# A change to a kernel

A Trainium2 kernel in raw Bass. Each change is traced through the code before it is run; then its result is given, and at the end why.

## The inputs

From the reference program:

~~~python
D_MODEL = 1024
BATCH = 1
SEQ = 512
DEPTH = 2
N_MIXERS = 4
HEAD_DIM = 64
ROPE_THETA = 500000.0
ROT_DIM = HEAD_DIM // 4
Q_BLOCK = 128
A_HEADS = 16
A_KV_HEADS = 4
A_WINDOW = 128
B_HEADS = 16
B_Q_RANK = 384
B_KV_RANK = 256
B_NOPE = 64
B_ROPE = 32
B_V = 64
C_HEADS = 16
C_KV_HEADS = 4
C_CMP_LEN = 32
C_CMP_STRIDE = 16
C_CMP_HIDDEN = 128
C_SEL_LEN = 64
C_N_SEL = 16
C_WINDOW = 512
D_HEADS = 8
D_SUB = 64
M_GROUPS = 4
M_PER_GROUP = 8
M_EXPERTS = M_GROUPS * M_PER_GROUP
M_TOPK = 2
M_HIDDEN = 512
LN_EPS = 1e-5
RMS_EPS = 1e-6
CTX_LEN = 256
GRID_W = 64
EPS = 1e-6
NEG_INF = -1e30
GLA_HEADS = 6
GLA_DK = 32
GLA_DV = 64
GLA_LOWRANK = 16
GLA_TAU = 16.0
GLA_CHUNK = 16
ROPE_BASE = 10000.0
SC_WIDTH = 256
SC_GROUPS = 4
NA_HEADS = 6
NA_DH = 64
NA_WIN_ROWS = 8
NA_WIN_COLS = 16
FFN_DIM = 2816
GLA_QK = GLA_HEADS * GLA_DK
GLA_V = GLA_HEADS * GLA_DV
NA_W = NA_HEADS * NA_DH
MIX_WIDTH = GLA_V + SC_WIDTH + NA_W
_drawn_inputs = setup_inputs
def setup_inputs(seed=0):
    out = dict(first_inputs(seed))
    for name, value in second_inputs(seed + 1).items():
        if name != "x":
            out[name + "_2"] = value
    return out
def setup_inputs(seed=0):
    import zlib
    import numpy as np
    out = dict(_drawn_inputs(seed))
    spreads = {}
    factors = {'a_sinks': 6.532,
     'b_q_norm': 8.0,
     'b_kv_norm': 7.293,
     'gla_wg2_fw_2': 2.717,
     'gla_bg_fw_2': 8.0,
     'gla_wg2_bw_2': 2.858,
     'gla_bg_bw_2': 8.0,
     'gla_norm_g_2': 6.408,
     'sc_conv_b_2': 8.0,
     'na_rpb_2': 64.0,
     'ffn_conv_b_2': 7.059,
     'norm_ffn_g_2': 2.954}
    for name, (base, spread) in spreads.items():
        noise = np.random.default_rng([zlib.crc32(name.encode()), seed]).standard_normal(out[name].shape)
        drawn = base * np.exp(spread * noise) if base else spread * noise
        out[name] = jnp.asarray(drawn.astype(out[name].dtype))
    for name, factor in factors.items():
        out[name] = (out[name] * factor).astype(out[name].dtype)
    return out
~~~

## The kernel

This version passes the check below. Parts that the changes do not touch are left out, as marked.

~~~python
import math
from contextlib import ExitStack
import numpy as np
import concourse.bass as bass
from concourse import mybir
F32 = mybir.dt.float32
F32R = mybir.dt.float32r
I32 = mybir.dt.int32
ALU = mybir.AluOpType
ACT = mybir.ActivationFunctionType
AX_X = mybir.AxisListType.X
P = 128
DM = 1024
KD = DM // P
# ... lines 15 to 19 left out
BANK = 512
# ... lines 21 to 30 left out
GROUPS, PER_GROUP, EXPERTS, HID = 4, 8, 32, 512
SENTINEL = 1 << 20
CAP = P // 2
ROUNDS = T // CAP
PAIRS = EXPERTS // 2
# ... lines 36 to 83 left out
    at, cols = {}, 0
    for name, a in parts.items():
        at[name] = (cols, a.shape[1])
        cols += a.shape[1]
    return at, np.concatenate([a.astype(np.float32) for a in parts.values()], 1)
# ... lines 89 to 91 left out
    def done(self, ins):
        self.n += 1
        ins.then_inc(self.sem, 1)
        self.eng.wait_ge(self.sem, self.n)
class Program:
# ... lines 97 to 116 left out
    def load(self, name, pairs):
        nc, sem = self.nc, self.Sems(self, name)
        loaded_sp, loaded_act = sem("loaded_sp"), sem("loaded_act")
        with nc.Block() as block:
            @block.sync
            def _(sp):
                for dst, src in pairs[0::2]:
                    sp.dma_start(dst, src).then_inc(loaded_sp, 16)
                sp.wait_ge(loaded_sp, 16 * len(pairs[0::2]))
            @block.scalar
            def _(act):
                for dst, src in pairs[1::2]:
                    act.dma_start(dst, src).then_inc(loaded_act, 16)
                if len(pairs) > 1:
                    act.wait_ge(loaded_act, 16 * len(pairs[1::2]))
        self.end(sem)
    def transpose(self, name, groups):
        nc, sem = self.nc, self.Sems(self, name)
        turned, out_v, out_a = sem("turned"), sem("out_v"), sem("out_a")
        banks = 8
        ident = self.const("ident")
        def psum_of(g):
            srcs, dst, _, _ = groups[g]
            w = srcs[0].shape[1]
            return self.ps[0:w, g % banks, 0:sum(s.shape[0] for s in srcs)]
        with nc.Block() as block:
            @block.tensor
            def _(pe):
                for g, (srcs, dst, _, _) in enumerate(groups):
                    if g >= banks:
                        pe.wait_ge(out_a if g % 2 else out_v, (g - banks) // 2 + 1)
                    at = 0
                    for s in srcs:
                        n = s.shape[0]
                        ins = pe.transpose(psum_of(g)[:, at:at + n], s, ident[0:n, 0:n])
                        at += n
                    ins.then_inc(turned, 1)
            @block.vector
            def _(dve):
                for g in range(0, len(groups), 2):
                    srcs, dst, scale, bias = groups[g]
                    dve.wait_ge(turned, g + 1)
                    if scale is None:
                        dve.tensor_copy(dst, psum_of(g)).then_inc(out_v, 1)
                    elif bias is None:
                        dve.tensor_scalar(dst, psum_of(g), scale, None, ALU.mult).then_inc(out_v, 1)
                    else:
                        dve.tensor_scalar(dst, psum_of(g), scale, bias, ALU.mult, ALU.add).then_inc(out_v, 1)
            @block.scalar
            def _(act):
                for g in range(1, len(groups), 2):
                    srcs, dst, scale, bias = groups[g]
                    act.wait_ge(turned, g + 1)
                    if scale is None:
                        act.copy(dst, psum_of(g)).then_inc(out_a, 1)
                    elif bias is None:
                        act.activation(dst, psum_of(g), ACT.Copy, scale=scale).then_inc(out_a, 1)
                    else:
                        act.activation(dst, psum_of(g), ACT.Identity, bias=bias, scale=scale).then_inc(out_a, 1)
        self.end(sem)
# ... lines 177 to 181 left out
        banks = 8
# ... lines 183 to 269 left out
        R, S, banks = 4, 2, 8
        ntok = X.shape[2]
        raw_in = [sem(f"raw_in{r}") for r in range(R)]
        high, low, used = sem("high"), sem("low"), sem("used")
# ... lines 274 to 276 left out
        WS = [self.sbuf(ctx, n, [P, S, BANK], F32R) for n in ("w_high", "w_low")]
        XS = [self.sbuf(ctx, n, [P, S, ntok], F32R) for n in ("x_high", "x_low")]
# ... lines 279 to 284 left out
        turn = [sum(1 for h in range(g) if by_act[h] == by_act[g]) for g in range(len(jobs))]
# ... lines 286 to 288 left out
        def tiles(eng, tile, between=None):
# ... lines 290 to 386 left out
    def attention(self, name, units, dk, dv=DH):
# ... lines 388 to 397 left out
        ident = self.const("ident")
        U = len(units)
        LAG = 3
        nk = [sum(k.shape[1] for k in u[1]) for u in units]
        S = [self.ps[:, 0:2, :].rearrange("p b n -> p (b n)"), self.ps[:, 2:4, :].rearrange("p b n -> p (b n)")]
        TP = self.ps[:, 4:6, :].rearrange("p b n -> p (b n)")
        O = [self.ps[:, 6, 0:dv], self.ps[:, 7, 0:dv]]
        with nc.Block() as block:
            @block.tensor
            def _(pe):
                def scores(u):
                    if u >= 2:
                        pe.wait_ge(masked, u - 1)
                    at = 0
# ... lines 412 to 416 left out
                def turn(u):
# ... lines 418 to 443 left out
            def _(dve):
# ... lines 445 to 455 left out
                for u in range(U):
# ... lines 457 to 460 left out
                    mask, at = units[u][2], 0
# ... lines 462 to 485 left out
            def _(act):
# ... lines 487 to 502 left out
                for u in range(U):
# ... lines 504 to 506 left out
                    act.copy(pT[:, u % 2, 0:nk[u]], TP[:, 0:nk[u]]).then_inc(turned_out, 1)
# ... lines 508 to 511 left out
    def norm(self, name, tiles, kind, eps, loads=()):
# ... lines 513 to 524 left out
        with nc.Block() as block:
# ... lines 526 to 531 left out
            def _(dve):
                order = Order(dve, step)
                order.done(dve.memset(eps_t[:, :], eps))
                for i, (src, dst, gain, bias) in enumerate(tiles):
                    for c, (a, b) in enumerate(pieces[i]):
                        ins_ = dve.bn_stats(bn[:, i, 6 * c:6 * c + 6], src[:, a:b])
                    order.done(ins_)
                for i in range(n):
                    ins_ = dve.bn_aggr(mv[:, i, 0:2], bn[:, i, 0:6 * len(pieces[i])])
# ... lines 541 to 546 left out
                dve.sem_inc(stats, 1)
# ... lines 548 to 552 left out
                dve.sem_inc(scales, 1)
                if loads:
                    dve.wait_ge(loaded, 16 * len(loads))
# ... lines 556 to 578 left out
            def _(pool):
                if biases:
                    pool.wait_ge(loaded, 16 * len(loads))
# ... lines 582 to 609 left out
    def transpose_rows(self, name, X, tiles, XT, scale=None, bias=None, at=0):
# ... lines 611 to 619 left out
    def window_layer(self):
        ins, H = self.ins, self.H
        with ExitStack() as outer:
            O = self.sbuf(outer, "o_rows", [P, NT, DM])
            with ExitStack() as ctx:
# ... lines 625 to 645 left out
                KT = self.sbuf(ctx, "kT", [P, A_KV, T])
# ... lines 647 to 688 left out
    def route(self, layer, cm):
# ... lines 690 to 692 left out
        with ExitStack() as ctx:
# ... lines 694 to 707 left out
            sb = lambda n, s, dt=F32: self.sbuf(ctx, n, s, dt)
# ... lines 709 to 716 left out
            both = sb("both", [P, NT, EXPERTS])
# ... lines 718 to 724 left out
            most, over, passes = sb("most", [P, 1]), sb("over", [P, ROUNDS - 1]), sb("passes", [P, 1])
# ... lines 726 to 728 left out
            CNT = self.ps[:, 1, 0:EXPERTS]
            bc = lambda a, n: a.unsqueeze(2).broadcast_to([P, NT, n])
            io = lambda n: iota[:, 0:n].unsqueeze(1).broadcast_to([P, NT, n])
            with nc.Block() as block:
                @block.sync
                def _(sp):
# ... lines 735 to 738 left out
                    sp.dma_start(cm["slots"][:, 1:1 + ROUNDS * PAIRS],
                                 table.rearrange("(p n) o -> p (n o)", p=P)).then_inc(listed, 16)
                    sp.wait_ge(rows_out, 16)
                    sp.wait_ge(listed, 16)
# ... lines 743 to 753 left out
                def _(dve):
# ... lines 755 to 767 left out
                    dve.sem_inc(grouped, 1)
# ... lines 769 to 779 left out
                    dve.sem_inc(ranked, 1)
                    order.done(dve.tensor_tensor(both[:, :, :], OH[0][:, :, :], OH[1][:, :, :], ALU.add))
                    dve.sem_inc(picked, 1)
# ... lines 783 to 804 left out
                    order.done(dve.scalar_tensor_tensor(out=second[:, :], in0=place_f, scalar=PAIRS / CAP,
                                                        in1=second[:, :], op0=ALU.mult, op1=ALU.add))
                    dve.scalar_tensor_tensor(out=address[:, :], in0=seat[:, :], scalar=P - PAIRS / CAP,
# ... lines 808 to 810 left out
                    for c in range(ROUNDS - 1):
                        order.done(dve.tensor_scalar(over[:, c:c + 1], most[:, :], float(CAP * (c + 1)), None, ALU.is_gt))
                    order.done(dve.tensor_reduce(passes[:, :], over[:, :], AX_X, ALU.add))
                    order.done(dve.tensor_scalar(cm["passes"][:, :], passes[:, :], 1.0, None, ALU.add))
                    order.done(dve.memset(cm["slots"][:, 0:1], SENTINEL))
                    order.done(dve.memset(cm["tokens"][:, ROUNDS * PAIRS:], SENTINEL))
                    dve.wait_ge(listed, 16)
                    order.done(dve.tensor_scalar(cm["tokens"][:, 0:ROUNDS * PAIRS], cm["slots"][:, 1:], 1, None,
# ... lines 819 to 826 left out
                def _(pe):
                    pe.wait_ge(picked, 1)
                    for t in range(NT):
                        for e in range(t):
                            pe.matmul(POS[:, t, :], ones, both[:, e, :], start=(e == 0), stop=False)
                        pe.matmul(POS[:, t, :], before, both[:, t, :], start=(t == 0), stop=True)
                    for t in range(NT):
                        ins_ = pe.matmul(CNT, ones, both[:, t, :], start=(t == 0), stop=(t == NT - 1))
                    ins_.then_inc(counted, 1)
            self.end(sem)
    def experts(self, layer, cm):
        nc, ins = self.nc, self.ins
        weights = [ins[f"moe_{n}"] for n in ("gate", "up", "down")]
# ... lines 840 to 849 stand in the diff
            gathered, scattered = sem("gathered"), sem("scattered")
            high, low, used = sem("high"), sem("low"), sem("used")
            x_turned, x_high, x_low = sem("x_turned"), sem("x_high"), sem("x_low")
            rest_out, folded, silu_done, hid_done, h_turned, h_high, h_low, y_out = (sem(n) for n in (
                "rest_out", "folded", "silu_done", "hid_done", "h_turned", "h_high", "h_low", "y_out"))
            stored, listed, cleared, blank, shift_in, free_to_move = (sem(n) for n in (
# ... lines 856 to 862 stand in the diff
            REST = sb("rest", [P, 2, HID], F32R)
            RAISE = sb("raise_rows", [P, P], F32R)
            HS = [sb(n, [P, 2, HID // P, P], F32R) for n in ("h_high", "h_low")]
            YS = sb("ys", [P, DM])
            primer = sb("primer", [1, 1])
            gidx, sidx = sb("gidx", [P, 1], I32), sb("sidx", [P, 1], I32)
            ident = self.const("ident")
            flat = lambda a: a.rearrange("p b n -> p (b n)")
            XB, YB = self.ps[:, 0:2, :], self.ps[:, 2:4, :]
            xb = flat(XB).rearrange("p (k b c) -> p k b c", k=KD, b=2)
            GU = [[self.ps[:, 4, :], self.ps[:, 5, :]], [self.ps[:, 6, :], self.ps[:, 7, :]]]
            HB = [self.ps[:, 4 + 2 * b, 0:HID // P * CAP].rearrange("p (k c) -> p k c", k=HID // P) for b in range(2)]
            def passes_of(eng):
# ... lines 876 to 887 stand in the diff
                    passes = passes_of(sp)
                    with sp.Fori(0, passes) as t:
# ... lines 890 to 910 stand in the diff
                    def gather():
                        pool.indirect_dma_start(out=XG[:, :], out_offset=None, in_=self.rows,
                                                in_offset=bass.IndirectOffsetOnAxis(ap=gidx[:, 0:1], axis=0),
                                                bounds_check=last_token, oob_is_err=False).then_inc(gathered, 16)
                    def scatter():
                        pool.indirect_dma_start(out=Y, out_offset=bass.IndirectOffsetOnAxis(ap=sidx[:, 0:1], axis=0),
                                                in_=YS[:, :], in_offset=None,
                                                bounds_check=last_assignment, oob_is_err=False).then_inc(scattered, 16)
                    pool.tensor_copy(gidx[:, :], cm["tokens"][:, 0:1]).then_inc(listed, 1)
                    pool.wait_ge(listed, 1)
# ... lines 921 to 936 stand in the diff
                    pool.tensor_copy(sidx[:, :], cm["slots"][:, bass.ds(n, 1)]).then_inc(listed, 1)
                    pool.wait_ge(listed, n * 2 + 2)
                    pool.wait_ge(y_out, n + 1)
                    pool.sem_inc(free_to_move, 1)
                    scatter()
                    pool.wait_ge(scattered, n * 16 + 16)
# ... lines 943 to 949 stand in the diff
                        pe.wait_ge(gathered, n * 16 + 16)
                        for k in range(KD):
# ... lines 952 to 1120 stand in the diff
        Y = self.Y[layer]
        with ExitStack() as ctx:
            sem = self.Sems(self, f"c{layer}")
            in_sp, step = [sem(f"in{t}") for t in range(NT)], sem("step")
            YT = self.sbuf(ctx, "y", [P, NT, 2, DM])
            with nc.Block() as block:
                @block.sync
                def _(sp):
                    for t in range(NT):
                        sp.dma_start(YT[:, t], Y[t * 2 * P:(t + 1) * 2 * P].rearrange("(p r) d -> p r d", r=2)).then_inc(in_sp[t], 16)
                @block.vector
                def _(dve):
                    order = Order(dve, step)
                    for t in range(NT):
                        order.done(dve.tensor_scalar(H[:, t, :], H[:, t, :], ALPHA, None, ALU.mult))
                        dve.wait_ge(in_sp[t], 16)
                        for r in range(2):
                            order.done(dve.scalar_tensor_tensor(out=H[:, t, :], in0=YT[:, t, r, :],
                                       scalar=cm["weight"][:, t, r:r + 1], in1=H[:, t, :], op0=ALU.mult, op1=ALU.add))
            self.end(sem)
    def moe_layer(self, layer):
        with ExitStack() as ctx:
            cm = {"weight": self.sbuf(ctx, "weight", [P, NT, 2]),
                  "passes": self.sbuf(ctx, "passes", [P, 1], I32),
                  "slots": self.sbuf(ctx, "slots", [P, 1 + ROUNDS * PAIRS], I32),
                  "tokens": self.sbuf(ctx, "tokens", [P, ROUNDS * PAIRS + 1], I32)}
            self.route(layer, cm)
            self.experts(layer, cm)
            self.combine(layer, cm)
        self.layer_norm(f"m{layer}_ln", layer, 1)
    def latent_layer(self):
        ins, H, nc = self.ins, self.H, self.nc
        with ExitStack() as outer:
            O = self.sbuf(outer, "o_rows", [P, NT, DM])
            with ExitStack() as ctx:
# ... lines 1156 to 1158 left out
                with ExitStack() as c2:
# ... lines 1160 to 1173 left out
                    half = B_ROPE // 2
# ... lines 1175 to 1205 left out
                KT = self.sbuf(ctx, "kT", [B_DQ, B_HEADS, T])
# ... lines 1207 to 1244 left out
    def modulation(self):
        nc, ins = self.nc, self.ins
        NM = 6 * DM
        with ExitStack() as ctx:
            CR = self.sbuf(ctx, "c_columns", [P, KD, 2])
            CP = self.sbuf(ctx, "c_padded", [P, KD, P])
            CS = [self.sbuf(ctx, n, [P, KD, P], F32R) for n in ("c_high", "c_low")]
# ... lines 1252 to 1257 left out
            cleared = sem("cleared")
            with nc.Block() as block:
                @block.vector
                def _(dve):
                    dve.memset(CP[:, :, :], 0.0).then_inc(cleared, 1)
                @block.scalar
                def _(act):
                    act.wait_ge(cleared, 1)
# ... lines 1266 to 1268 left out
            BLOCKS, UNIT, R, S = DEPTH * NM // BANK, KD * BANK // 2, 4, 4
            sem = self.Sems(self, "mod")
            raw_in = [sem(f"raw_in{u}") for u in range(R)]
            high, low, used, added = sem("high"), sem("low"), sem("used"), sem("added")
            WR = self.sbuf(ctx, "w_raw", [P, R, UNIT])
            WS = [self.sbuf(ctx, n, [P, S, UNIT], F32R) for n in ("w_high", "w_low")]
            rows_flat = rows[:, :, :].rearrange("v l n -> v (l n)")
            with nc.Block() as block:
                @block.sync
                def _(sp):
                    with sp.Fori(0, BLOCKS // 2) as i:
                        for u in range(R):
                            sp.wait_ge(low, i * R + u + 1)
                            sp.dma_start(WR[:, u, :], ins["w_ada"][bass.ds(i * 2 + u // 2, 1)].rearrange(
                                "e p n -> p (e n)")[:, u % 2 * UNIT:(u % 2 + 1) * UNIT]).then_inc(raw_in[u], 16)
                @block.scalar
                def _(act):
                    act.sem_inc(used, S)
                    with act.Fori(0, BLOCKS // 2) as i:
                        for u in range(R):
                            act.wait_ge(raw_in[u], i * 16 + 16)
                            act.wait_ge(used, i * R + u + 1)
                            act.copy(WS[0][:, u % S, :], WR[:, u, :]).then_inc(high, 1)
                @block.vector
                def _(dve):
                    dve.sem_inc(low, R)
                    dve.sem_inc(added, 2)
                    def add(i, b):
                        dve.wait_ge(used, i * R + (2 * b + 2 + S))
                        out = rows_flat[:, bass.ds(i * (2 * BANK) + b * BANK, BANK)]
                        dve.tensor_tensor(out, self.ps[0:2, b, :], out, ALU.add).then_inc(added, 1)
                    def body(i, first=False):
                        for u in range(R):
                            dve.wait_ge(high, i * R + u + 1)
                            dve.tensor_tensor(WS[1][:, u % S, :], WR[:, u, :], WS[0][:, u % S, :].bitcast(F32),
                                              ALU.subtract).then_inc(low, 1)
# ... lines 1305 to 1313 left out
                def _(pe):
                    with pe.Fori(0, BLOCKS // 2) as i:
                        for u in range(R):
                            pe.wait_ge(low, i * R + (u + 1 + R))
                            if u % 2 == 0:
                                pe.wait_ge(added, i * 2 + (u // 2 + 1))
                            for k in range(KD // 2):
                                kk = u % 2 * (KD // 2) + k
                                for c, w in ((0, 0), (0, 1), (1, 0)):
                                    ins_ = pe.matmul(self.ps[:, u // 2, :], CS[c][:, kk, :],
                                                     WS[w][:, u % S, k * BANK:(k + 1) * BANK],
                                                     start=(kk == 0 and c + w == 0), stop=(kk == KD - 1 and c == 1))
                            ins_.then_inc(used, 1)
# ... lines 1327 to 1357 left out
    def gates(self, ctx, name, layer, part, vectors):
        G = self.sbuf(ctx, "gates", [P, vectors, DM])
# ... lines 1360 to 1362 left out
    def mixer_layer(self, layer):
# ... lines 1364 to 1366 left out
        with ExitStack() as outer:
            MX = self.sbuf(outer, "mixT", [P, KD, T + TC])
            UG = self.sbuf(outer, "u_gla", [P, NTT, 2 * QK + GV + 2 * GLA_LR])
# ... lines 1370 to 1417 left out
            with ExitStack() as ctx:
                G = self.gates(ctx, f"g1_{layer}", layer, 2, 1 if last else 2)
# ... lines 1420 to 1492 left out
    def gated_linear(self, layer, UG, UR, LR, MX, upd):
# ... lines 1494 to 1502 left out
        with ExitStack() as outer:
            ON = self.sbuf(outer, "gla_rows", [P, upd, GV])
            with ExitStack() as ctx:
                KE = self.sbuf(ctx, "k_end", [P, NTT, 2, QK])
# ... lines 1507 to 1509 left out
                with ExitStack() as c2:
                    G = self.sbuf(c2, "log_gate", [P, NTT, 2 * QK])
# ... lines 1512 to 1517 left out
                    nh, half = 2 * GLA_H, GLA_DK // 2
# ... lines 1519 to 1539 left out
    def decays(self, layer, UG, G, QD, KI, KE, DEC, slot, SL):
        nc = self.nc
        NC8 = P // CHUNK
        with ExitStack() as ctx:
# ... lines 1544 to 1547 left out
            E = self.sbuf(ctx, "exps", [P, 2, 3, 2 * QK])
            DP = self.ps[0:HG * GLA_DK, 4, 0:4 * NCH].rearrange("p (d g c) -> p d g c", d=2, g=2)
            BP = lambda t: self.ps[:, 2 * (t % 2), 0:2 * QK]
            EP = lambda t: self.ps[:, 2 * (t % 2) + 1, 0:2 * QK]
            with nc.Block() as block:
                @block.vector
                def _(dve):
# ... lines 1555 to 1560 left out
                    dve.scalar_tensor_tensor(out=g_flat, in0=g_flat, scalar=0.0, in1=a_flat,
                                             op0=ALU.min, op1=ALU.subtract).then_inc(g_done, 1)
                    for t in range(NTT):
                        dve.wait_ge(exps, t + 1)
                        b = t % 2
                        for d in range(2):
# ... lines 1567 to 1570 left out
                            ins_ = dve.tensor_tensor(KE[:, t, d, :], E[:, b, 2, c], UG[:, t, QK:2 * QK], ALU.mult)
# ... lines 1572 to 1811 left out
        tiles = NT if last else NTT
# ... lines 1813 to 1833 left out
        UNIT = KD * 2 * P
        with ExitStack() as ctx:
            sem = self.Sems(self, f"up{layer}")
            raw_in, taps_in = sem("raw_in"), sem("taps_in")
            high, low, multiplied = sem("high"), sem("low"), sem("multiplied")
# ... lines 1839 to 1881 left out
                    def raise_(f, b):
                        act.wait_ge(raw_in, f * 16 + 16)
                        act.wait_ge(multiplied, f + 1)
                        act.copy(WS[0][:, b, :], W[:, :]).then_inc(high, 1)
# ... lines 1886 to 1904 left out
                    def lower(f, b):
                        dve.wait_ge(high, f + 1)
                        dve.tensor_tensor(WS[1][:, b, :], W[:, :], WS[0][:, b, :].bitcast(F32),
                                          ALU.subtract).then_inc(low, 1)
# ... lines 1909 to 1941 left out
            self.ps = ctx.enter_context(nc.psum_tensor("banks", [P, 8, BANK], F32))
# ... lines 1943 to 2030 left out
~~~

## The check

Each version is built for the chip and then run in the instruction-level simulator with its race detector on. The run must end, and the outputs must be finite and agree with the reference within bounds. A version can fail by a data race, a semaphore race, a deadlock, NaN or inf, wrong values, a read of memory that it has not written, or a refusal by the build. The simulator fills memory that was never written with NaN and refuses most reads of bytes that still belong to an earlier tile. The race detector takes semaphore waits and drains, with what follows from them, as order. Queue order serves between TensorE's matmuls and transposes, except in the row-tile case below; on another engine it does not order a compute instruction's write after an earlier compute instruction's read, whatever the distance. It also counts as data races, when nothing orders them, two engines on one PSUM bank and 32-partition quadrant, reads included; two matmuls from different row tiles of one tiling mode into one bank and quadrant; and two Pool instructions in which different Q7 cores both read or both write the same 16 partitions, the cores being counted from each operand's start partition. A wait on an engine's compute instruction covers its earlier compute instructions. Most reads of SBUF or PSUM bytes last written under another tensor's name are refused, padding included.

## Change 1, to the kernel above

~~~diff
--- before.py
+++ after.py
@@ -840,10 +840,11 @@
         base = layer * EXPERTS
         Y = self.Y[layer]
         UNIT = KD * HID // 2
-        ORDER = [(m, b, half) for b in range(2) for m in range(2) for half in range(2)] + \
-                [(2, b, half) for b in range(2) for half in range(2)]
+        ORDER = [(m, b, half) for m, b in ((0, 0), (1, 0), (2, 1), (0, 1), (1, 1), (2, 0)) for half in range(2)]
         NU = len(ORDER)
-        RAW, SPLIT = 6, 4
+        LATE = (4, 5)
+        RAW, HIGH, LOW = 6, 6, 4
+        TURN = 1
         with ExitStack() as ctx:
             sem = self.Sems(self, f"e{layer}")
             raw_in = [sem(f"raw_in{r}") for r in range(RAW)]
@@ -856,7 +857,7 @@
                 "stored", "listed", "cleared", "blank", "shift_in", "free_to_move"))
             sb = lambda n, s, dt=F32: self.sbuf(ctx, n, s, dt)
             WR = sb("w_raw", [P, RAW, UNIT])
-            WS = [sb("w_high", [P, SPLIT, UNIT], F32R), sb("w_low", [P, SPLIT, UNIT], F32R)]
+            WS = [sb("w_high", [P, HIGH, UNIT], F32R), sb("w_low", [P, LOW, UNIT], F32R)]
             XG = sb("xg", [P, DM])
             XS = sb("x_split", [P, KD, 2, 2, CAP], F32R)
             SG, HD = sb("sg", [CAP, 2, HID]), sb("hid", [CAP, 2, HID])
@@ -876,12 +877,14 @@
                 return eng.value_load(cm["passes"][0:1, 0:1], min_val=1, max_val=ROUNDS)
             def stationary(b, kk):
                 return XS[:, kk, b].rearrange("p s c -> p (s c)")
+            done = lambda n, v: n * NU + (v + 1 + HIGH)
             with nc.Block() as block:
                 @block.sync
                 def _(sp):
                     def load(v, i):
                         m, b, half = ORDER[v]
-                        sp.dma_start(WR[:, v % RAW, :], weights[m][bass.ds(i + (base + PAIRS * b), 1)].rearrange(
+                        e = i + (base + PAIRS * b)
+                        sp.dma_start(WR[:, v % RAW, :], weights[m][bass.ds(e, 1)].rearrange(
                             "e p n -> p (e n)")[:, half * UNIT:(half + 1) * UNIT]).then_inc(raw_in[v % RAW], 16)
                     for v in range(RAW):
                         load(v, 0)
@@ -890,21 +893,24 @@
                         with sp.Fori(0, PAIRS - 1) as i:
                             for v in range(NU):
                                 sp.wait_ge(low, (t * PAIRS + i) * NU + (v + 1))
-                                load((v + RAW) % NU, i + (v + RAW) // NU)
+                                nv = (v + RAW) % NU
+                                load(nv, i + 1 if v + RAW >= NU and nv not in LATE else i)
                         for v in range(NU):
                             sp.wait_ge(low, t * (PAIRS * NU) + ((PAIRS - 1) * NU + v + 1))
-                            load((v + RAW) % NU, 0 if v + RAW >= NU else PAIRS - 1)
+                            nv = (v + RAW) % NU
+                            load(nv, 0 if v + RAW >= NU and nv not in LATE else PAIRS - 1)
                     for r in range(RAW):
                         sp.wait_ge(raw_in[r], passes * (PAIRS * 16 * (NU // RAW)) + 16)
                     sp.sem_inc(free_to_move, 1)
                 @block.gpsimd
                 def _(pool):
                     pool.memset(XG[:, :], 0.0).then_inc(cleared, 1)
+                    pool.memset(HD[:, 1, :], 0.0).then_inc(cleared, 1)
                     for s in range(2):
                         pool.memset(HS[s][:, :, :, :].bitcast(F32), 0.0).then_inc(cleared, 1)
                     pool.memset(REST[:, :, :].bitcast(F32), 0.0).then_inc(cleared, 1)
                     pool.memset(primer[:, :], 0.0).then_inc(cleared, 1)
-                    pool.wait_ge(cleared, 5)
+                    pool.wait_ge(cleared, 6)
                     pool.sem_inc(stored, 1)
                     passes = passes_of(pool)
                     last_token, last_assignment = pool.to_reg(T - 1), pool.to_reg(2 * T - 1)
@@ -921,16 +927,16 @@
                     gather()
                     with pool.Fori(0, passes) as t, pool.Fori(0, PAIRS) as i:
                         n = t * PAIRS + i
+                        pool.wait_ge(x_turned, n + 1)
+                        pool.tensor_copy(gidx[:, :], cm["tokens"][:, bass.ds(n + 1, 1)]).then_inc(listed, 1)
+                        pool.wait_ge(listed, n * 2 + 2)
+                        pool.sem_inc(free_to_move, 1)
+                        gather()
                         pool.tensor_copy(sidx[:, :], cm["slots"][:, bass.ds(n, 1)]).then_inc(listed, 1)
-                        pool.wait_ge(listed, n * 2 + 2)
+                        pool.wait_ge(listed, n * 2 + 3)
                         pool.wait_ge(y_out, n + 1)
                         pool.sem_inc(free_to_move, 1)
                         scatter()
-                        pool.wait_ge(x_turned, n + 1)
-                        pool.tensor_copy(gidx[:, :], cm["tokens"][:, bass.ds(n + 1, 1)]).then_inc(listed, 1)
-                        pool.wait_ge(listed, n * 2 + 3)
-                        pool.sem_inc(free_to_move, 1)
-                        gather()
                         pool.wait_ge(scattered, n * 16 + 16)
                         pool.sem_inc(stored, 1)
                     n = passes * PAIRS
@@ -943,7 +949,7 @@
                     pool.wait_ge(gathered, n * 16 + 16)
                 @block.tensor
                 def _(pe):
-                    pe.sem_inc(used, SPLIT)
+                    pe.sem_inc(used, HIGH)
                     pe.sem_inc(folded, 2)
                     passes = passes_of(pe)
                     def turn_x(n):
@@ -952,169 +958,220 @@
                             ins_ = pe.transpose(XB[:, k // 4, (k % 4) * P:(k % 4 + 1) * P],
                                                 XG[:, k * P:(k + 1) * P], ident)
                         ins_.then_inc(x_turned, 1)
+                    def unit(v):
+                        m, b, half = ORDER[v]
+                        h, l = v % HIGH, v % LOW
+                        if m < 2:
+                            for k in range(KD // 2):
+                                kk = half * (KD // 2) + k
+                                for w, s in ((0, h), (1, l)):
+                                    ins_ = pe.matmul(GU[b][m], stationary(b, kk),
+                                                     WS[w][:, s, k * BANK:(k + 1) * BANK],
+                                                     start=(kk == 0 and w == 0), stop=(kk == KD - 1 and w == 1))
+                        else:
+                            tiles = HID // P
+                            for k in range(tiles // 2):
+                                kk = half * (tiles // 2) + k
+                                for x, w, s in ((0, 0, h), (0, 1, l), (1, 0, h)):
+                                    for c in range(2):
+                                        ins_ = pe.matmul(YB[:, c, :], HS[x][:, b, kk, :],
+                                                         WS[w][:, s, (k * 2 + c) * BANK:(k * 2 + c + 1) * BANK],
+                                                         start=(b == 0 and kk == 0 and x + w == 0),
+                                                         stop=(b == 1 and kk == tiles - 1 and x == 1),
+                                                         skip_group_check=True)
+                        ins_.then_inc(used, 1)
+                    def fold(n, b, m):
+                        pe.wait_ge(rest_out, n * 4 + (2 * b + m + 1))
+                        pe.matmul(GU[b][m], RAISE[:, :], REST[:, m, :], start=False, stop=True,
+                                  skip_group_check=True).then_inc(folded, 1)
+                    def turn_h(b):
+                        for k in range(HID // P):
+                            ins_ = pe.transpose(HB[b][:, k, :], HD[:, b, k * P:(k + 1) * P], ident[0:CAP, 0:CAP])
+                        ins_.then_inc(h_turned, 1)
                     turn_x(0)
                     pe.wait_ge(shift_in, 1)
-                    pe.wait_ge(cleared, 5)
-                    with pe.Fori(0, passes) as t, pe.Fori(0, PAIRS) as i:
-                        n = t * PAIRS + i
-                        def unit(v):
-                            m, b, half = ORDER[v]
-                            s = v % SPLIT
-                            pe.wait_ge(low, n * NU + (v + 1))
-                            if m < 2:
-                                for k in range(KD // 2):
-                                    kk = half * (KD // 2) + k
-                                    for w in range(2):
-                                        ins_ = pe.matmul(GU[b][m], stationary(b, kk),
-                                                         WS[w][:, s, k * BANK:(k + 1) * BANK],
-                                                         start=(kk == 0 and w == 0), stop=(kk == KD - 1 and w == 1))
-                            else:
-                                tiles = HID // P
-                                for k in range(tiles // 2):
-                                    kk = half * (tiles // 2) + k
-                                    for x, w in ((0, 0), (0, 1), (1, 0)):
-                                        for c in range(2):
-                                            ins_ = pe.matmul(YB[:, c, :], HS[x][:, b, kk, :],
-                                                             WS[w][:, s, (k * 2 + c) * BANK:(k * 2 + c + 1) * BANK],
-                                                             start=(b == 0 and kk == 0 and x + w == 0),
-                                                             stop=(b == 1 and kk == tiles - 1 and x == 1))
-                            ins_.then_inc(used, 1)
-                        def fold(b, m):
-                            pe.wait_ge(rest_out, n * 4 + (2 * b + m + 1))
-                            pe.matmul(GU[b][m], RAISE[:, :], REST[:, m, :], start=False, stop=True,
-                                      skip_group_check=True).then_inc(folded, 1)
-                        def turn_h(b):
-                            pe.wait_ge(hid_done, n * 2 + (b + 3))
+                    pe.wait_ge(blank, 1)
+                    pe.wait_ge(cleared, 6)
+                    with pe.Fori(0, passes) as t, pe.Fori(0, PAIRS // TURN) as i:
+                        for turn in range(TURN):
+                            n = t * PAIRS + i * TURN + turn
+                            at = lambda v: n * NU + (v + 1)
+                            pe.wait_ge(x_low, n * 2 + 1)
+                            pe.wait_ge(h_low, n * 2 + 1)
+                            pe.wait_ge(low, at(0))
+                            unit(0)
+                            pe.wait_ge(low, at(1))
+                            unit(1)
+                            pe.wait_ge(hid_done, n * 2 + 1)
                             pe.sem_inc(free_to_move, 1)
-                            for k in range(HID // P):
-                                ins_ = pe.transpose(HB[b][:, k, :], HD[:, b, k * P:(k + 1) * P], ident[0:CAP, 0:CAP])
-                            ins_.then_inc(h_turned, 1)
-                        pe.wait_ge(x_low, n + 1)
-                        pe.wait_ge(h_low, n * 2 + 1)
-                        unit(0)
-                        unit(1)
-                        pe.wait_ge(hid_done, n * 2 + 1)
-                        unit(2)
-                        unit(3)
-                        fold(0, 0)
-                        pe.wait_ge(h_low, n * 2 + 2)
-                        unit(4)
-                        fold(0, 1)
-                        unit(5)
-                        pe.wait_ge(hid_done, n * 2 + 2)
-                        unit(6)
-                        fold(1, 0)
-                        turn_h(0)
-                        unit(7)
-                        pe.wait_ge(h_low, n * 2 + 3)
-                        pe.wait_ge(y_out, n + 1)
-                        unit(8)
-                        fold(1, 1)
-                        unit(9)
-                        turn_h(1)
-                        turn_x(n + 1)
-                        pe.wait_ge(h_low, n * 2 + 4)
-                        unit(10)
-                        unit(11)
-                done = lambda n, v: n * NU + (v + 1 + SPLIT)
+                            turn_h(1)
+                            pe.wait_ge(low, at(2))
+                            unit(2)
+                            pe.wait_ge(low, at(3))
+                            unit(3)
+                            fold(n, 0, 0)
+                            pe.wait_ge(x_low, n * 2 + 2)
+                            turn_x(n + 1)
+                            pe.wait_ge(h_low, n * 2 + 2)
+                            pe.wait_ge(low, at(4))
+                            unit(4)
+                            pe.wait_ge(low, at(5))
+                            unit(5)
+                            fold(n, 0, 1)
+                            pe.wait_ge(low, at(6))
+                            unit(6)
+                            pe.wait_ge(low, at(7))
+                            unit(7)
+                            pe.wait_ge(hid_done, n * 2 + 2)
+                            pe.sem_inc(free_to_move, 1)
+                            turn_h(0)
+                            pe.wait_ge(low, at(8))
+                            unit(8)
+                            pe.wait_ge(low, at(9))
+                            unit(9)
+                            fold(n, 1, 0)
+                            pe.wait_ge(h_low, n * 2 + 3)
+                            pe.wait_ge(y_out, n + 1)
+                            pe.wait_ge(low, at(10))
+                            unit(10)
+                            pe.wait_ge(low, at(11))
+                            unit(11)
+                            fold(n, 1, 1)
+                    n = passes * PAIRS
+                    pe.wait_ge(hid_done, n * 2 + 1)
+                    pe.sem_inc(free_to_move, 1)
+                    turn_h(1)
+                    pe.wait_ge(h_low, n * 2 + 2)
+                    pe.wait_ge(low, n * NU + 3)
+                    unit(4)
+                    pe.wait_ge(low, n * NU + 4)
+                    unit(5)
                 @block.vector
                 def _(dve):
                     dve.memset(self.ps[:, 2:4, :], 0.0).then_inc(blank, 1)
-                    dve.sem_inc(hid_done, 2)
-                    dve.sem_inc(h_low, 2)
+                    dve.sem_inc(hid_done, 1)
+                    dve.sem_inc(h_low, 1)
                     passes = passes_of(dve)
-                    def lower(n, v):
-                        dve.wait_ge(high, n * NU + (v + 1))
-                        dve.tensor_tensor(WS[1][:, v % SPLIT, :], WR[:, v % RAW, :],
-                                          WS[0][:, v % SPLIT, :].bitcast(F32), ALU.subtract).then_inc(low, 1)
-                    def lower_x(n):
-                        dve.wait_ge(x_high, n + 1)
-                        dve.tensor_tensor(XS[:, :, :, 1, :], xb, XS[:, :, :, 0, :].bitcast(F32),
+                    def lower(v, highs, free):
+                        dve.wait_ge(high, highs)
+                        if free is not None:
+                            dve.wait_ge(used, free)
+                        dve.tensor_tensor(WS[1][:, v % LOW, :], WR[:, v % RAW, :],
+                                          WS[0][:, v % HIGH, :].bitcast(F32), ALU.subtract).then_inc(low, 1)
+                    def lower_x(n, b):
+                        dve.wait_ge(x_high, n * 2 + (b + 1))
+                        dve.tensor_tensor(XS[:, :, b, 1, :], xb[:, :, b], XS[:, :, b, 0, :].bitcast(F32),
                                           ALU.subtract).then_inc(x_low, 1)
-                    lower_x(0)
-                    lower(0, 0)
-                    lower(0, 1)
-                    with dve.Fori(0, passes) as t, dve.Fori(0, PAIRS) as i:
-                        n = t * PAIRS + i
-                        def hidden(b):
-                            dve.wait_ge(silu_done, n * 2 + (b + 1))
-                            dve.wait_ge(folded, n * 4 + (2 * b + 4))
-                            dve.tensor_tensor(HD[:, b, :], SG[:, b, :], GU[b][1][0:CAP, :], ALU.mult).then_inc(hid_done, 1)
-                        def lower_h(b):
-                            dve.wait_ge(h_high, n * 2 + (b + 1))
-                            at = slice(b * CAP, (b + 1) * CAP)
-                            dve.tensor_tensor(HS[1][:, b, :, at], HB[b], HS[0][:, b, :, at].bitcast(F32),
-                                              ALU.subtract).then_inc(h_low, 1)
-                        for v in range(2, 9):
-                            lower(n, v)
-                        hidden(0)
-                        lower(n, 9)
-                        lower(n, 10)
-                        lower_h(0)
-                        lower(n, 11)
-                        lower(n + 1, 0)
-                        hidden(1)
-                        lower(n + 1, 1)
-                        lower_h(1)
-                        lower_x(n + 1)
+                    def lower_h(b, turns):
+                        dve.wait_ge(h_high, turns)
+                        at = slice(b * CAP, (b + 1) * CAP)
+                        dve.tensor_tensor(HS[1][:, b, :, at], HB[b], HS[0][:, b, :, at].bitcast(F32),
+                                          ALU.subtract).then_inc(h_low, 1)
+                    lower_x(0, 0)
+                    lower_x(0, 1)
+                    lower(0, 1, None)
+                    lower(1, 2, None)
+                    dve.wait_ge(cleared, 6)
+                    with dve.Fori(0, passes) as t, dve.Fori(0, PAIRS // TURN) as i:
+                        for turn in range(TURN):
+                            n = t * PAIRS + i * TURN + turn
+                            def low_of(n, v):
+                                lower(v, n * NU + (v + 1), n * NU + (v + 1 + HIGH - LOW))
+                            def hidden(b):
+                                dve.wait_ge(silu_done, n * 2 + (b + 1))
+                                dve.wait_ge(folded, n * 4 + (2 * b + 4))
+                                dve.tensor_tensor(HD[:, b, :], SG[:, b, :], GU[b][1][0:CAP, :],
+                                                  ALU.mult).then_inc(hid_done, 1)
+                            low_of(n, 2)
+                            low_of(n, 3)
+                            low_of(n, 4)
+                            lower_h(1, n * 2 + 1)
+                            low_of(n, 5)
+                            low_of(n, 6)
+                            low_of(n, 7)
+                            hidden(0)
+                            lower_x(n + 1, 0)
+                            low_of(n, 8)
+                            low_of(n, 9)
+                            low_of(n, 10)
+                            lower_h(0, n * 2 + 2)
+                            low_of(n, 11)
+                            low_of(n + 1, 0)
+                            low_of(n + 1, 1)
+                            hidden(1)
+                            lower_x(n + 1, 1)
+                    n = passes * PAIRS
+                    dve.wait_ge(low, n * NU + 2)
+                    lower(4, n * NU + 3, None)
+                    lower_h(1, n * 2 + 1)
+                    lower(5, n * NU + 4, None)
                 @block.scalar
                 def _(act):
                     act.copy(RAISE[:, :], self.const("raise_rows")).then_inc(shift_in, 1)
                     passes = passes_of(act)
-                    def raise_(n, v):
-                        turns = NU // RAW
-                        act.wait_ge(raw_in[v % RAW], n * (16 * turns) + (16 * (v // RAW) + 16))
-                        act.wait_ge(used, n * NU + (v + 1))
-                        act.copy(WS[0][:, v % SPLIT, :], WR[:, v % RAW, :]).then_inc(high, 1)
-                    def raise_x(n):
-                        act.wait_ge(x_turned, n + 1)
-                        act.copy(XS[:, :, :, 0, :], xb).then_inc(x_high, 1)
-                    def y_copy(n):
+                    def raise_(v, loads, free):
+                        act.wait_ge(raw_in[v % RAW], loads)
+                        act.wait_ge(used, free)
+                        act.copy(WS[0][:, v % HIGH, :], WR[:, v % RAW, :]).then_inc(high, 1)
+                    def high_of(n, v):
+                        raise_(v, n * (16 * (NU // RAW)) + (16 * (v // RAW) + 16), n * NU + (v + 1))
+                    def raise_x(n, b):
+                        act.copy(XS[:, :, b, 0, :], xb[:, :, b]).then_inc(x_high, 1)
+                    def raise_h(b, turns):
+                        act.wait_ge(h_turned, turns)
+                        act.copy(HS[0][:, b, :, b * CAP:(b + 1) * CAP], HB[b]).then_inc(h_high, 1)
+                    def y_copy(n, used_up):
+                        act.wait_ge(used, used_up)
                         act.wait_ge(stored, n + 1)
                         act.copy(YS[:, :], flat(YB)).then_inc(y_out, 1)
-                    raise_x(0)
-                    raise_(0, 0)
-                    raise_(0, 1)
-                    act.wait_ge(blank, 1)
-                    act.wait_ge(cleared, 5)
-                    with act.Fori(0, passes) as t, act.Fori(0, PAIRS) as i:
-                        n = t * PAIRS + i
-                        def rest(b, m):
-                            act.wait_ge(used, done(n, 4 * b + 2 * m + 1))
-                            act.wait_ge(folded, n * 4 + (2 * b + m + 1))
-                            act.copy(REST[CAP:P, m, :], GU[b][m][CAP:P, :]).then_inc(rest_out, 1)
-                        def silu(b):
-                            act.wait_ge(folded, n * 4 + (2 * b + 3))
-                            act.activation(SG[:, b, :], GU[b][0][0:CAP, :], ACT.Silu).then_inc(silu_done, 1)
-                        def raise_h(b):
-                            act.wait_ge(h_turned, n * 2 + (b + 1))
-                            act.copy(HS[0][:, b, :, b * CAP:(b + 1) * CAP], HB[b]).then_inc(h_high, 1)
+                    act.wait_ge(x_turned, 1)
+                    raise_x(0, 0)
+                    act.wait_ge(x_low, 1)
+                    raise_x(0, 1)
+                    high_of(0, 0)
+                    high_of(0, 1)
+                    act.wait_ge(cleared, 6)
+                    with act.Fori(0, passes) as t, act.Fori(0, PAIRS // TURN) as i:
                         act.activation(primer[:, :], primer[:, :], ACT.Silu)
-                        raise_(n, 2)
-                        raise_(n, 3)
-                        act.wait_ge(used, n * NU + SPLIT)
-                        y_copy(n)
-                        raise_(n, 4)
-                        raise_(n, 5)
-                        rest(0, 0)
-                        raise_(n, 6)
-                        raise_(n, 7)
-                        rest(0, 1)
-                        silu(0)
-                        raise_(n, 8)
-                        raise_(n, 9)
-                        rest(1, 0)
-                        raise_(n, 10)
-                        raise_h(0)
-                        raise_(n, 11)
-                        rest(1, 1)
-                        silu(1)
-                        raise_(n + 1, 0)
-                        raise_(n + 1, 1)
-                        raise_h(1)
-                        raise_x(n + 1)
-                    act.wait_ge(used, passes * (PAIRS * NU) + SPLIT)
-                    y_copy(passes * PAIRS)
+                        for turn in range(TURN):
+                            n = t * PAIRS + i * TURN + turn
+                            def rest(b, m, used_up):
+                                act.wait_ge(used, used_up)
+                                act.wait_ge(folded, n * 4 + (2 * b + m + 1))
+                                act.copy(REST[CAP:P, m, :], GU[b][m][CAP:P, :]).then_inc(rest_out, 1)
+                            def silu(b):
+                                act.wait_ge(folded, n * 4 + (2 * b + 3))
+                                act.activation(SG[:, b, :], GU[b][0][0:CAP, :], ACT.Silu).then_inc(silu_done, 1)
+                            high_of(n, 2)
+                            high_of(n, 3)
+                            high_of(n, 4)
+                            rest(0, 0, done(n, 1))
+                            raise_h(1, n * 2 + 1)
+                            high_of(n, 5)
+                            high_of(n, 6)
+                            rest(0, 1, done(n, 3))
+                            silu(0)
+                            high_of(n, 7)
+                            act.wait_ge(x_turned, n + 2)
+                            raise_x(n + 1, 0)
+                            high_of(n, 8)
+                            y_copy(n, done(n, 5))
+                            high_of(n, 9)
+                            high_of(n, 10)
+                            rest(1, 0, done(n, 7))
+                            raise_h(0, n * 2 + 2)
+                            high_of(n, 11)
+                            high_of(n + 1, 0)
+                            rest(1, 1, done(n, 9))
+                            silu(1)
+                            high_of(n + 1, 1)
+                            act.wait_ge(x_turned, n + 2)
+                            raise_x(n + 1, 1)
+                    n = passes * PAIRS
+                    raise_(4, n * (16 * (NU // RAW)) + 16, n * NU + 5)
+                    raise_h(1, n * 2 + 1)
+                    raise_(5, n * (16 * (NU // RAW)) + 16, n * NU + 6)
+                    y_copy(n, n * NU + (2 + HIGH))
             self.end(sem)
     def combine(self, layer, cm):
         nc, H = self.nc, self.H
~~~

### Trace

**Step 1. The diff, hunk by hunk.**
- ORDER becomes gate b0 (v0,1), up b0 (2,3), down b1 (4,5), gate b1 (6,7), up b1 (8,9), down b0 (10,11). `LATE = (4, 5)`, `HIGH, LOW = 6, 4`, `TURN = 1`.
- `w_high` goes from 4 to 6 slots, `w_low` stays at 4.
- `done` moves up and uses HIGH.
- SP: index of each reload, with LATE units keeping the old pair.
- Pool: memset of `HD[:, 1, :]`, `cleared` counts to 6, gather before scatter.
- PE: new unit order, `turn_h(1)` moved into the next trip, tail of units 4 and 5.
- DVE: `lower` also waits on `used`, `lower_x` per b, tail.
- ACT: `raise_x` per b, new order, `y_copy` after unit 5, tail.

**Step 2. Raw loads.** Does each unit find the right expert? In trip i, v=0..5 loads nv=6..11 with i; v=6..9 loads nv=0..3 with i+1; v=10,11 loads nv=4,5 with i. Units 4,5 of trip i+1 thus hold pair i's down weights, as intended. The last trip loads 0..3 with 0 and 4,5 with PAIRS-1, which serves the next pass or the tail. Trip 0 has pair 0's weights in 4,5, finite. Each slot gets 1+2n loads, matching SP's `passes * (PAIRS * 16 * (NU // RAW)) + 16` and ACT's tail `n*32 + 16`. A reload waits on `low` of the unit that held the slot, and `lower` waited on `high`, so both readers are finished.

**Step 3. Split slots.** Let g = n*12+v. `used` starts at 6, and after unit g it is g+7. A high slot's former tenant is g-6, needing `used` g+1: `high_of` waits exactly that. A low slot's former tenant is g-4, needing g+3: `low_of` waits `v + 1 + HIGH - LOW` = v+3. The preloop `lower(0, 1, None)` and `lower(1, 2, None)` meet fresh slots. DVE's read of the high slot is covered too, since the old unit waited on its `low`.

In the tail with N = passes*PAIRS, ACT rewrites high slots 4 and 5, last used by units 10 and 11: `used` N*12+5 and N*12+6, as written. DVE rewrites low slots 0 and 1, just filled by `low_of(N, 0)` and `(N, 1)`; could the two writes be unordered? `dve.wait_ge(low, n * NU + 2)` orders them. The readers of those slots, units 8 and 9, were awaited by those `low_of` calls. `high` and `low` then reach N*12+3 and +4, as the waits ask.

**Step 4. Hidden rows, banks 4 to 7.** HB[0] is in GU[0][0]'s bank 4, HB[1] in bank 6. `hid_done` starts at 1; hidden(0) of n gives 2n+2, hidden(1) 2n+3. `turn_h(1)` in trip n waits 2n+1, which is hidden(1) of n-1; that waited on `silu_done`, so bank 6 has no reader left. `turn_h(0)` waits 2n+2. `h_low` starts at 1; lower_h(1) gives 2n+2, lower_h(0) 2n+3. Unit 0 of n waits 2n+1, closing bank 4; units 4 and 6 follow 2n+2, closing bank 6; unit 10 follows 2n+3. `h_turned` is 2n+1, then 2n+2, in the order that `raise_h` and `lower_h` expect. Unit 2 of n+1 writes bank 5 after hidden(0) of n, and unit 8 writes bank 7 after hidden(1), both through `hid_done`.

HD, SG and HS rewrites: hidden(1) of n follows lower_h(1) of n, hence `turn_h(1)` of n. silu(1) of n follows raise_h(1), whose turn followed hidden(1) of n-1. HS[.][:,1] is rewritten after `h_turned` 2n+1, past units 4,5 of n-1. REST waits on `folded` n*4+2b+m+1, the previous fold of that m. These are ordered by the stated semaphores.

**Step 5. The first trip's empty half.** Does `turn_h(1)` at n=0 read unwritten bytes? `pool.memset(HD[:, 1, :], 0.0)` is one of six increments, and PE waits `cleared` 6. HS becomes 0, so units 4,5 write or add 0 to banks 2,3, which DVE cleared and `blank` orders; whichever way the written-bits stand, the result is 0. The PSUM page of the Trainium skill says a matmul without the first flag adds where the bit is set and overwrites where clear, so zero is the safe seed. The scatter for n=0 uses the sentinel column.

**Step 6. Output sums.** Units 10,11 of n open banks 2,3 (`start` at b==0, kk==0), units 4,5 of n+1 add to them. Between lie only writes to banks 0,1 and 4 to 7, so the bits survive. `y_copy(n)` waits `done(n, 5)` = 12n+12, after unit 5; unit 10 waits `y_out` n+1. The column `slots[:, n]` belongs to pair n-1. The tail `y_copy` waits N*12+8, units 4 and 5 past N*12+6. `stored` n+1 keeps YS from a scatter in flight.

**Step 7. X, banks 0 and 1.** Both halves b read both banks, so ACT's second read must not meet DVE's first. Before the loop `act.wait_ge(x_low, 1)` stands between. In the loop no such line stands before `raise_x(n + 1, 1)`; is it open? ACT earlier ran rest(1,1), waiting `done(n, 9)`; unit 9 needs `low_of(n, 9)`, which on DVE follows lower_x(n+1, 0). A wait on an engine's compute instruction covers its earlier compute instructions, so that pair is ordered. lower_x(n+1, 1) waits `x_high` 2n+4.

`turn_x(n + 1)` waits `x_low` 2n+2, both reads of pair n done. raise_x(n+1, 0) overwrites XS b=0 after x_turned n+2, which covers units 0..3; raise_x(n+1, 1) follows unit 9, the last use of b=1.

**Step 8. Pool.** Gather n+1 waits x_turned n+1, so XG has been read, and gidx's old gather was awaited. `listed` runs 1, then 2n+2 and 2n+3; the epilogue's 2n+2 fits. sidx is rewritten after `scattered`. HD's memset starts at partition 0, so core numbering agrees with later Pool operations.

**Step 9. Deadlock.** Middle trip: PE units 0,1, turn_h(1), 2,3 need previous-trip units 10 and 11 only. ACT rest(0,0) needs unit 1. turn_x(n+1) needs Pool's gather, which needs y_out n from the previous trip. ACT rest(0,1) needs unit 3; high 7 needs fold(0,0); hidden(0) needs fold(0,1), after unit 5. y_copy needs unit 5 and stored n+1; unit 9 needs high 9 behind it. rest(1,0) needs unit 7, which needs low 7, before hidden(0) on DVE. lower_h(0) needs raise_h(0), after turn_h(0). low 11 needs unit 7, and the next low 0 and 1 need units 8 and 9; high (n+1, 1) follows silu(1), needing fold(1,0). Every arrow points backwards. In the tail, raise_4, turn_h(1), raise_h, lower_h, raise_5 also unwind.

**Step 10. Space.** `w_high` grows by 2 × 8 KiB. The expert buffers come to about 164.5 KiB: WR 48, high 48, low 32, HS 8, XS 8, the rest about 20. H and the constants are in left-out lines, so the total cannot be formed against 208 KiB; H at four tiles would add 16 KiB.

**Step 11. Weighing.** No fault found. The riskiest access is ACT's second read of banks 0,1 in `raise_x(n + 1, 1)`, closed by `rest(1, 1, done(n, 9))`. The remaining doubt is unseen SBUF use. The forecast is a pass.

Verdict before the run: it passes the check (chance of passing: 85 in 100).

### Result

The version passed the check. It also gave the right result on a Trainium2 chip.

## Why change 1 passed

A near version failed with a data race:

~~~text
PsumBankConflict: PSUM bank conflict (core 0): DVE READ(banks) and the earlier Activation READ(banks) both use PSUM bank 0, partitions 0-31, and nothing orders them: the earlier instruction is Activation instruction #310 and engine DVE is only synchronized with Activation instructions through #309.
Prior Instruction I-4829 : ACT TensorCopy out=[dt.float32r@x_split_180_set+128:[[2048, 128], [256, 8], [1, 64]]] in=[dt.float32@banks_set+64:[[4096, 128], [128, 8], [1, 64]]]  update:S[e0_x_high_159]++1
[cut]
~~~

From that version to this one:

~~~diff
--- before.py
+++ after.py
@@ -1102,4 +1102,5 @@
                             lower_x(n + 1, 1)
                     n = passes * PAIRS
+                    dve.wait_ge(low, n * NU + 2)
                     lower(4, n * NU + 3, None)
                     lower_h(1, n * 2 + 1)
@@ -1126,4 +1127,5 @@
                     act.wait_ge(x_turned, 1)
                     raise_x(0, 0)
+                    act.wait_ge(x_low, 1)
                     raise_x(0, 1)
                     high_of(0, 0)
~~~

The change splits the X copy by `b`, so ACT and DVE each make two reads of banks 0 and 1. `xb[:, :, b]` interleaves the halves in steps of 64, so each half touches both banks. `lower_x(0, 0)` waits only for `x_high` 1, which `raise_x(0, 0)` raises, so the following `raise_x(0, 1)` could run beside it.

The near version's message fits this. I-4829 reads `banks_set+64` and writes `x_split_180_set+128`, which is the `b` = 1 half, and it updates `x_high`. DVE is ordered only through #309, one instruction earlier. The DVE reader is not named; it is likely `lower_x(0, 0)`. `act.wait_ge(x_low, 1)` puts `raise_x(0, 1)` after that read.

The rule that two engines on one bank and quadrant conflict, reads included, comes from the message and the check; the Trainium skill's PSUM page reports the same on silicon.

In the loop no `x_low` wait stands there. `rest(1, 1, done(n, 9))` serves instead: unit 9 waits for `low` n*12+10, and DVE issues `low_of(n, 9)` after `lower_x(n + 1, 0)`. A wait on an engine's compute instruction covers its earlier compute instructions, so `raise_x(n + 1, 1)` is ordered. `lower_x(n + 1, 1)` then waits for `x_high` 2n+4.

The trace in hindsight. Step 7 decided it: it saw that both halves read both banks, and named `act.wait_ge(x_low, 1)` before the loop and unit 9's chain within it.

Step 9 has a false count: units 0,1, turn_h(1), 2,3 "need previous-trip units 10 and 11 only". `turn_h(1)` waits for `hid_done` 2n+1, raised by `hidden(1)` of trip n-1, which needs `silu(1)` and `fold(n - 1, 1, 1)`; unit 0 also waits for `x_low` 2n+1. All of these lie in the previous trip, so the conclusion stands.

Step 10 left the space total open, because H and the constants are in left-out lines; the build and the pass settle that it fits. The separate chip result was right as well.

To carry over. When one PSUM read by two engines is split into halves that still share banks, check the second half's read by one engine against the first half's read by the other, before the loop as well as inside it.
